# A change to a kernel

A Trainium2 kernel in Tile. Each change is traced through the code before it is run; then its result is given, and at the end why.

## The inputs

From the reference program:

~~~python
D_MODEL = 2048
BATCH = 1
SEQ = 256
DEPTH = 1
HEAD_DIM = 64
N_Q_HEADS = 16
N_KV_HEADS = 2
GQA_GROUP = N_Q_HEADS // N_KV_HEADS
ATTN_WIDTH = N_Q_HEADS * HEAD_DIM
KV_WIDTH = N_KV_HEADS * HEAD_DIM
WINDOW = 128
BLOCK = 128
MIX_WIDTH = D_MODEL
CONV_WIDTH = MIX_WIDTH - ATTN_WIDTH
CONV_GROUP_SIZE = 64
N_CONV_GROUPS = CONV_WIDTH // CONV_GROUP_SIZE
CONV_KERNEL = 31
IN_WIDTH = ATTN_WIDTH + 2 * KV_WIDTH + 2 * CONV_WIDTH
D_FF = 5632
LN_EPS = 1e-5
DEEPNORM_ALPHA = (2.0 * DEPTH) ** 0.25
DEEPNORM_BETA = (8.0 * DEPTH) ** -0.25
ATTN_SCALE = 1.0 / math.sqrt(HEAD_DIM)
kernel_name = "hymba_swa_sink_conformer_conv_macaron_deepnorm"
_drawn_inputs = setup_inputs
def setup_inputs(seed: int = 0) -> dict:
    key = jax.random.key(seed)
    ks = jax.random.split(key, 24)
    L = DEPTH
    nrm = lambda k, shape, s: jax.random.normal(k, shape, jnp.float32) * s
    gain = lambda k, n: 1.0 + nrm(k, (L, n), 0.02)
    return {
        "x": nrm(ks[0], (BATCH, SEQ, D_MODEL), 1.0),
        "ffn1_w_gate": nrm(ks[1], (L, D_MODEL, D_FF), D_MODEL ** -0.5),
        "ffn1_w_up": nrm(ks[2], (L, D_MODEL, D_FF), D_MODEL ** -0.5),
        "ffn1_w_down": nrm(ks[3], (L, D_FF, D_MODEL), D_FF ** -0.5 * DEEPNORM_BETA),
        "ln1_g": gain(ks[4], D_MODEL),
        "ln1_b": nrm(ks[5], (L, D_MODEL), 0.02),
        "w_in": nrm(ks[6], (L, D_MODEL, IN_WIDTH), D_MODEL ** -0.5),
        "b_in": nrm(ks[7], (L, IN_WIDTH), 0.02),
        "attn_sinks": nrm(ks[8], (L, N_Q_HEADS), 0.5),
        "conv_dw_w": nrm(ks[9], (L, CONV_KERNEL, CONV_WIDTH), CONV_KERNEL ** -0.5),
        "conv_dw_b": nrm(ks[10], (L, CONV_WIDTH), 0.02),
        "conv_ln_g": gain(ks[11], CONV_WIDTH),
        "conv_ln_b": nrm(ks[12], (L, CONV_WIDTH), 0.02),
        "w_out": nrm(ks[13], (L, MIX_WIDTH, D_MODEL), MIX_WIDTH ** -0.5 * DEEPNORM_BETA),
        "b_out": nrm(ks[14], (L, D_MODEL), 0.02),
        "ln2_g": gain(ks[15], D_MODEL),
        "ln2_b": nrm(ks[16], (L, D_MODEL), 0.02),
        "ffn2_w_gate": nrm(ks[17], (L, D_MODEL, D_FF), D_MODEL ** -0.5),
        "ffn2_w_up": nrm(ks[18], (L, D_MODEL, D_FF), D_MODEL ** -0.5),
        "ffn2_w_down": nrm(ks[19], (L, D_FF, D_MODEL), D_FF ** -0.5 * DEEPNORM_BETA),
        "ln3_g": gain(ks[20], D_MODEL),
        "ln3_b": nrm(ks[21], (L, D_MODEL), 0.02),
    }
def setup_inputs(seed=0):
    import zlib
    import numpy as np
    out = dict(_drawn_inputs(seed))
    spreads = {}
    factors = {'ln1_g': 2.81,
     'b_in': 6.866,
     'attn_sinks': 48.72,
     'conv_dw_b': 6.252,
     'conv_ln_g': 102.507,
     'conv_ln_b': 102.192,
     'b_out': 29.601,
     'ln2_g': 2.712,
     'ln2_b': 2.874,
     'ln3_g': 23.669,
     'ln3_b': 22.844,
     'ln1_b': 5.714}
    for name, (base, spread) in spreads.items():
        noise = np.random.default_rng([zlib.crc32(name.encode()), seed]).standard_normal(out[name].shape)
        drawn = base * np.exp(spread * noise) if base else spread * noise
        out[name] = __import__('jax').numpy.asarray(drawn.astype(out[name].dtype))
    for name, factor in factors.items():
        out[name] = (out[name] * factor).astype(out[name].dtype)
    return out
~~~

## The kernel

This version passes the check below. Parts that the changes do not touch are left out, as marked.

~~~python
import math
from contextlib import ExitStack
import concourse.bass as bass
import concourse.tile as tile
from concourse import mybir
from concourse._compat import with_exitstack
from concourse.masks import make_identity
F32 = mybir.dt.float32
F32R = mybir.dt.float32r
BF16 = mybir.dt.bfloat16
I32 = mybir.dt.int32
AF = mybir.ActivationFunctionType
ALU = mybir.AluOpType
AX = mybir.AxisListType
PSUM = bass.MemoryType.PSUM
P = 128
D = 2048
S = 256
DFF = 5632
KT = D // P
JT = DFF // P
PARTS = ((0, 16), (16, 32), (32, 44))
KINDS = ("SCCSCCCC", "SCCSCCCC", None)
BLOCKS = {"S": 7, "C": 4}
UP = (
    ((2, "C"), (3, "C"), (0, "S"), (4, "C"), (1, "S"), (5, "C"), (6, "C"), (7, "C")),
    ((0, "S"), (2, "C"), (3, "C"), (1, "S"), (4, "C"), (5, "C"), (6, "C"), (7, "C")),
)
SUMMED = (0, 1)
JG = 2
NC_ = D // 512
HD = 64
NT = 8
CK = 31
ALPHA = 2.0 ** 0.25
SCALE = 1.0 / math.sqrt(HD)
EPS = 1e-5
NEG = -1e30
RSQRT_SEED = float(0x5F3759DF)
RAW_BUFS = 4
RING = 8
LEAD = 7
SKEW = 6
BEHIND = 7
AHEAD = 1.2
PACE = 0.64
LAST = 8
BC = 6
ORDER = "ccqqccqqccqqcc"
CAP = 1.6
FILL = 4.0
CONV_AT = (1, 3, 1)
HB = 5
TURNS = 4
WARM = 15
POOL_FIRST = (2, 3)
POOL_SPLITS = range(8, 76)
ZB = 5
LN_AT = (
    {0: "z0 z1 z2 z3", 5: "t0 t1 | s0 s1", 6: "l t2 t3 | s2", 7: "l | s3", 8: "l", 9: "l"},
    {0: "z0 z1", 1: "l", 2: "l z2 z3", 3: "w", 6: "t0 t1 | s0", 7: "l t2 t3 | s1", 8: "l | s2", 9: "l | s3", 10: "l"},
)
ATT = ((1, 1, 3, 3, 6, 8, 9), (1, 2, 4, 4, 6, 8, 9))
ENGINES = {getattr(mybir.EngineType, e) for e in ("PE", "DVE", "Activation", "Pool", "SP")}
class Steps:
    def __init__(self, nc, pool, sources, head, pooled, xT, x_raw, xcat):
        self.nc, self.pool, self.sources, self.head, self.pooled = nc, pool, sources, head, pooled
        self.xT, self.x_raw, self.xcat = xT, x_raw, xcat
        self.loaded = self.open = self.whole = self.done = self.used = self.now = 0
        self.jobs, self.ready, self.pending, self.sets = [], {}, [], 0
        self.later, self.background, self.backlog = [], None, 0.0
        self.paced, self.soon = False, []
        self.most = len(sources)
        n = KT // 2
        self.order = [g * n + t for t in range(TURNS) for g in range(2)]
        self.order += [g * n + t for g in range(2) for t in range(TURNS, n)]
    def get_x(self, k0, nk):
        k = slice(k0, k0 + nk)
        src = self.xT[k0 // 2].rearrange("p (k n) -> p k n", k=2)
        self.nc.sync.dma_start(self.x_raw[:, k], src)
        self.jobs.append((None, self.x_raw[:, k], self.xcat[:, k]))
    def get(self, raw, n, at, width):
        src = self.sources[n][:, at : at + width] if n >= 4 else self.head[n, at // 512]
        self.nc.sync.dma_start(raw[:, at : at + width], src)
        self.jobs.append((n, raw[:, at : at + width], at))
    def raw(self):
        n = self.loaded
        self.loaded += 1
        self.open += 1
        return self.pool.tile([P, 1024], F32, tag="raw", name=f"raw{n}", bufs=RAW_BUFS)
# ... lines 91 to 111 left out
    def load_set(self, n):
        raws = [self.raw(), self.extra.tile([P, 1024], F32, tag="rawx", name=f"rawx{n}", bufs=2)]
        self.sets += 1
        self.loaded += 3
        for raw, src in zip(raws, self.sources[n][0]):
            self.nc.sync.dma_start(raw, src)
        for i, work in enumerate((self.zeroth, self.first, self.second, self.third)):
            self.jobs.append((n + i, raws, work))
    def upper(self, n, raw):
        pair = [self.pool.tile([P, 1024], F32R, tag=t, name=f"{t}{n}", bufs=RING) for t in ("hi", "lo")]
        raw = raw if isinstance(raw, list) else [raw]
# ... lines 123 to 126 left out
        def lower():
            for x_, hi, lo in parts:
                self.nc.vector.tensor_tensor(out=lo, in0=x_, in1=hi.bitcast(F32), op=ALU.subtract)
            self.vector(1.14 if len(raw) * w == 1024 else 0.6)
            self.ready[n] = pair
            while self.whole in self.ready:
                self.whole += 1
        return lower
    def flush(self, most=9):
        while most > 0 and self.pending:
            self.pending.pop(0)()
            most -= 1
    def sub(self, out, a, b):
        self.nc.vector.tensor_tensor(out=out, in0=a, in1=b, op=ALU.subtract)
        self.vector(0.6)
    def zeroth(self, n, raws):
        zero = self.upper(n, raws[0])
        self.flush()
        raws.append(zero)
    def first(self, n, raws):
        a, b = ([r[:, :512], r[:, 512:]] for r in raws[:2])
        t = [self.act.tile([P, 512], F32, tag="bc", name=f"sum{n}", bufs=BC) for _ in range(2)]
        raws.append(t)
        self.sub(t[0], b[0], a[0])
        self.sub(t[1], b[1], t[0])
        self.pending = [raws[2], self.upper(n, t)]
    def second(self, n, raws):
        b = [raws[1][:, :512], raws[1][:, 512:]]
        self.sub(b[0], b[1], b[0])
        self.pending.append(self.upper(n, raws[1]))
        self.flush(1)
    def third(self, n, raws):
        a1 = raws[0][:, 512:]
        self.sub(a1, a1, raws[3][1])
        three = self.upper(n, a1)
        self.flush(1)
        def ended():
            three()
            self.open -= 1
            self.sets -= 1
            self.load()
        self.pending.append(ended)
    def split(self):
        nc = self.nc
        if not self.jobs:
            return self.flush()
        n, raw, at = self.jobs.pop(0)
        if callable(at):
            at(n, raw)
            self.load()
        elif n is None:
            nc.scalar.copy(at[:, :, 0, :], raw)
            nc.vector.tensor_tensor(out=at[:, :, 1, :], in0=raw, in1=at[:, :, 0, :].bitcast(F32), op=ALU.subtract)
        elif self.paced and raw.shape[1] == 1024:
            lower = self.upper(n, raw)
            self.flush()
            self.jobs.pop(0)
            def ended():
                lower()
                self.open -= 1
                self.load()
            self.pending.append(ended)
        else:
            if n not in self.ready:
                self.ready[n] = [
                    self.pool.tile([P, 1024], F32R, tag=t, name=f"{t}{n}", bufs=RING) for t in ("hi", "lo")
                ]
            cols = slice(at, at + raw.shape[1])
            hi, lo = (t[:, cols] for t in self.ready[n])
            nc.scalar.copy(hi, raw)
            self.flush()
            eng = nc.gpsimd if n in self.pooled else nc.vector
            eng.tensor_tensor(out=lo, in0=raw, in1=hi.bitcast(F32), op=ALU.subtract)
            if eng is nc.vector:
                self.vector(1.16, 1.3)
            if cols.stop == 1024:
                self.whole = n + 1
        while self.jobs and self.jobs[0][0] == "free":
            self.jobs.pop(0)
            self.open -= 1
            self.load()
    def ahead(self, most):
        while most > 0 and self.jobs:
            n = self.jobs[0][0]
            if n is not None and n >= min(self.used + LEAD, self.done + RING, self.most):
                self.flush(most)
                break
            self.split()
            most -= 1
    def can(self):
        n = self.jobs[0][0] if self.jobs else None
        return bool(self.jobs) and (n is None or n < min(self.used + LEAD, self.done + RING, self.most))
    def pace(self, us, ending=False):
        self.tensor(us)
        while self.backlog < AHEAD and not ending:
            more = self.can() or self.pending
            if self.soon and (not more or self.whole - self.used >= 3):
                self.soon.pop(0)()
            elif self.can():
                self.split()
            elif self.pending:
                self.flush(1)
            else:
                break
    def drain(self):
        while self.soon:
            self.soon.pop(0)()
    def take(self):
        n = self.used
        self.used += 1
        while n >= self.whole:
            if self.pending:
                self.flush(1)
            else:
                self.split()
        return self.ready.pop(n)
    def release(self):
        self.done += 1
    def until(self, n=None):
        self.most = len(self.sources) if n is None else self.used + n
    def at(self, delay, work, after=False):
        self.later.append((self.now + delay, after, work))
    def vector(self, us, ready=0.0):
        self.backlog = max(self.backlog, ready) + us
    def tensor(self, us):
        self.backlog = max(0.0, self.backlog - us)
    def tick(self, us):
        self.tensor(us)
        if self.background is not None:
            self.background()
    def step(self, us=2.6):
        self.now += 1
        self.tensor(us)
        for after in (False, True):
            due = [x for x in self.later if x[0] <= self.now and x[1] == after]
            self.later = [x for x in self.later if not (x[0] <= self.now and x[1] == after)]
            for x in due:
                x[2]()
            if not after and not self.paced:
                self.drain()
                self.ahead(2)
        if self.background is not None:
            self.background()
@with_exitstack
# ... lines 271 to 273 left out
):
    nc = tc.nc
    const = ctx.enter_context(tc.tile_pool(name="const", bufs=1))
    small = ctx.enter_context(tc.tile_pool(name="small", bufs=4))
    wpool = ctx.enter_context(tc.tile_pool(name="wpool", bufs=1))
    act = ctx.enter_context(tc.tile_pool(name="act", bufs=1))
    dram = ctx.enter_context(tc.tile_pool(name="dram", bufs=2, space=bass.MemoryType.DRAM))
    psA = ctx.enter_context(tc.tile_pool(name="psA", bufs=2, space=PSUM))
    psB, psC = (ctx.enter_context(tc.tile_pool(name=n, bufs=2, space=PSUM)) for n in ("psB", "psC"))
    xcat = act.tile([P, KT, 2, S], F32R, tag="xcat", name="xcat0")
    sources = []
    def add_set(kind, both):
        sources.extend(both if kind == "C" else [(both, n) for n in range(4)])
    def down_order(n):
        half = n // 2
        order = [(c, t) for c in range(NC_) for t in range(half)]
        if n <= NT:
            return order
        return sorted(order, key=lambda x_: (x_[0] // 2, x_[0] < 2 and x_[1] >= half - 2, x_[0], x_[1]))
    def add_ffn(wu, wd):
        for (j0, j1), kinds in zip(PARTS, KINDS):
# ... lines 295 to 318 left out
    xt = act.tile([P, 2, D], F32, tag="xt", name="xt")
    st = Steps(nc, wpool, sources, head, pooled, xT, xt.rearrange("p b (k n) -> p (b k) n", n=S), xcat)
    st.load()
    ones = act.tile([P, 1024], BF16, tag="z", name="ones", bufs=ZB)
    nc.vector.memset(ones[:, :256], 1.0)
    idle = psA.tile([P, 2, 512], F32, tag="gu", name="idle")
    for _ in range(WARM):
        nc.tensor.matmul(idle[:, 0, :256], ones[:, :P], ones[:, :256], start=True, stop=True)
    ident = const.tile([P, P], F32, name="ident")
    make_identity(nc, ident)
    mask = const.tile([P, 3 * P], BF16, name="mask")
# ... lines 330 to 335 left out
    bias = const.tile([P, 26], F32, name="bias")
    cw_sb = const.tile([P, NT, CK], F32, name="cw_sb")
    cp_sb = const.tile([P, 3, NT], F32, name="cp_sb")
    psink = const.tile([P, NT, 2, 2], F32, name="psink")
    nsink = const.tile([P, NT, 2, 2], F32, name="nsink")
    def load_constants():
        nc.sync.dma_start(bias, b_in)
        nc.sync.dma_start(cw_sb, cw)
        nc.sync.dma_start(cp_sb, cpar)
        nc.sync.dma_start(
            psink, sinks.rearrange("t b h -> (t b h)").partition_broadcast(P).rearrange("p (t b h) -> p t b h", t=NT, b=2)
        )
        nc.gpsimd.tensor_scalar(out=nsink, in0=psink, scalar1=-1.0, scalar2=None, op0=ALU.mult)
        nc.gpsimd.tensor_scalar(out=bias[:, 18:], in0=bias[:, 18:], scalar1=0.5, scalar2=None, op0=ALU.mult)
        nc.gpsimd.tensor_scalar(out=cw_sb, in0=cw_sb, scalar1=0.5, scalar2=None, op0=ALU.mult)
    def load_tokens(b):
        nc.sync.dma_start(xt[:, b], x[b * P : (b + 1) * P, :])
        st.at(4, lambda: nc.scalar.mul(xt[:, b], xt[:, b], ALPHA))
    def row_chunk(r, c, name):
        t = act.tile([P, 512], F32, tag="bc", name=name, bufs=BC)
        nc.sync.dma_start(t, rows[r, c * 512 : (c + 1) * 512].partition_broadcast(P))
        return t
    waiting = []
    def settle():
        if waiting:
            waiting.pop(0)()
    def evacuate(ps, b, c, factor, stats, stay=False, at=0):
        width = ps.shape[1]
        x_ = xt[:, b, c * 512 + at : c * 512 + at + width]
        y = ps if stay else x_
        nc.vector.scalar_tensor_tensor(out=y, in0=ps, scalar=factor, in1=x_, op0=ALU.mult, op1=ALU.add)
        st.vector(0.66, 0.3)
        if stats is not None:
            settle()
            w = 512 * NC_ // stats[b].shape[1]
            for g in range(0, width, w):
                nc.vector.bn_stats(out=stats[b][:, (512 * c + at + g) // w, :], in_=y[:, g : g + w])
    def new_stats(name, parts=1):
        tiles = [small.tile([P, NC_ * (1 + b), 6], F32, tag=f"st{b}", name=f"{name}{b}", bufs=1) for b in range(2)]
        return [t[:, : NC_ * (parts if b else 1)] for b, t in enumerate(tiles)]
    def rsqrt(var, y, between=()):
        v = small.tile([P, 1], F32, tag="rs_v", name="rs_v")
        w = small.tile([P, 1], F32, tag="rs_w", name="rs_w")
        t = small.tile([P, 1], F32, tag="rs_t", name="rs_t")
# ... lines 380 to 390 left out
    def norm_to_features(b, stats, par, gcol, xc):
# ... lines 392 to 394 left out
        def turn(c):
            if c % 2 == 0:
                tps.append(psA.tile([P, 2, 4, P], F32, tag="gu", name=f"tp{b}_{c}"))
            tp = tps[c // 2][:, c % 2]
            for k in range(4):
                nc.tensor.transpose(tp[:, k], zs[c][:, k * P : (k + 1) * P], ident)
        def scale(c):
            tp = tps[c // 2][:, c % 2]
            k4, cols = slice(4 * c, 4 * c + 4), slice(b * P, (b + 1) * P)
            full = zs[c].rearrange("p (k n) -> p k n", k=4)
            for k in range(4):
                g, be = (lnp[:, gcol + n, 4 * c + k : 4 * c + k + 1] for n in range(2))
                nc.scalar.activation(full[:, k], tp[:, k], AF.Identity, scale=g, bias=be)
            nc.scalar.copy(xc[:, k4, 0, cols], full)
            waiting.append(lambda: nc.vector.tensor_tensor(
                out=xc[:, k4, 1, cols], in0=full, in1=xc[:, k4, 0, cols].bitcast(F32), op=ALU.subtract
            ))
        def centre(c):
            zs[c] = act.tile([P, 512], F32, tag="z", name=f"z{b}_{c}", bufs=ZB)
            nc.vector.scalar_tensor_tensor(
                out=zs[c], in0=xt[:, b, c * 512 : (c + 1) * 512], scalar=mv[:, 0:1],
                in1=rp.to_broadcast([P, 512]), op0=ALU.subtract, op1=ALU.mult,
            )
        parts = {"z": centre, "t": turn, "s": scale, "l": lambda c: settle(), "w": lambda c: st.until()}
        if b == 0:
            st.until(behind)
        nc.vector.bn_aggr(out=mv, in_=stats[b].rearrange("p c s -> p (c s)"))
        rsqrt(mv[:, 1:2], r, waiting)
        rp = (psB, psC)[b].tile([P, 512], F32, tag="acc", name=f"rp{b}")[:, 0:1]
        nc.vector.tensor_copy(rp, r)
        for at, plan in LN_AT[b].items():
            at += behind - SKEW if b == 1 and at >= SKEW else 0
            for late, names in enumerate(plan.split("|")):
                for name in names.split():
                    work = lambda part=parts[name[0]], c=int(name[1:] or 0): part(c)
                    work() if at == 0 else st.at(at, work, late == 1)
    def residuals(par, row, more, eng, start, every):
        def scale():
            for b in range(2):
                nc.vector.tensor_scalar(
                    out=par[:, b, 3:4], in0=par[:, b, 2:3], scalar1=ALPHA, scalar2=None, op0=ALU.mult
                )
                nc.vector.tensor_scalar(
                    out=par[:, b, 1:2], in0=par[:, b, 0:1], scalar1=par[:, b, 3:4], scalar2=-1.0,
                    op0=ALU.mult, op1=ALU.mult,
                )
        st.at(start, scale)
        for c in range(NC_):
            at = start + 1 + c * every
            def get(c=c, at=at):
                g, be = row_chunk(row, c, f"rg{row}_{c}"), row_chunk(row + 1, c, f"rb{row}_{c}")
                bo = row_chunk(more, c, f"ro{row}_{c}") if more is not None else None
                ys = [xt[:, b, c * 512 : (c + 1) * 512] for b in range(2)]
                def on(out, a, b_, op):
                    def work():
                        eng.tensor_tensor(out=out, in0=a, in1=b_, op=op)
                        if eng is nc.vector:
                            st.vector(0.6)
                    return (lambda: st.soon.append(work)) if st.paced else work
                work = [lambda: nc.scalar.mul(be, be, ALPHA)]
                if more is not None:
                    work.append(on(be, be, bo, ALU.add))
                for b in range(2):
                    work.append(lambda b=b: nc.scalar.activation(
                        ys[b], ys[b], AF.Identity, scale=par[:, b, 3:4], bias=par[:, b, 1:2]
                    ))
# ... lines 461 to 464 left out
    def norm_to_rows(b, stats, par, gb, store, kept):
# ... lines 466 to 469 left out
        def parts(c):
            at = 0
            for y in ins[c]:
                yield y, slice(at, at + y.shape[1])
                at += y.shape[1]
        def scaled(c):
            for y, cols in parts(c):
                nc.vector.scalar_tensor_tensor(
                    out=y, in0=y, scalar=mv[:, 0:1], in1=gb[c][0][:, cols], op0=ALU.subtract, op1=ALU.mult
                )
        def last(c):
            for y, cols in parts(c):
                nc.vector.scalar_tensor_tensor(
                    out=ys[c][:, cols], in0=y, scalar=r, in1=gb[c][1][:, cols], op0=ALU.mult, op1=ALU.add
                )
            store(b, c, ys[c], nc.sync)
        if b == 0:
            scaled(0)
            rsqrt(mv[:, 1:2], r, [lambda c=c: scaled(c) for c in range(1, NC_)])
        else:
            s = small.tile([P, 1], F32, tag="rs_v", name="rs_s")
            w = small.tile([P, 1], F32, tag="rs_w", name="rs_w")
            t = small.tile([P, 1], F32, tag="rs_t", name="rs_t")
            y = small.tile([P, 1], F32, tag="rs_y", name="rs_y")
# ... lines 494 to 511 left out
    def mm3(ps, s_hi, s_lo, m_hi, m_lo, start, stop):
        nc.tensor.matmul(ps, s_hi, m_hi, start=start, stop=False)
        nc.tensor.matmul(ps, s_hi, m_lo, start=False, stop=False)
        nc.tensor.matmul(ps, s_lo, m_hi, start=False, stop=stop)
    def block(x_, k, b):
        return x_[:, k, b * P : (b + 1) * P] if x_.shape[2] == S else x_[:, 2 * k + b]
    def token_mm(ps, lhs, k0, t, nk, b, w):
        for q in range(2):
            k = 2 * t + q
            x_ = [block(y, k0 + k, b) for y in lhs]
            n = slice(q * 512, (q + 1) * 512)
            mm3(ps, *x_, w[0][:, n], w[1][:, n], k == 0, k == nk - 1)
    def token_mm_part(ps, lhs, t, nk, b, w, low):
        for q in range(2):
            k = 2 * t + q
            at = (slice(None), k, slice(b * P, (b + 1) * P))
            n = slice(q * 512, (q + 1) * 512)
            if low:
                nc.tensor.matmul(ps, lhs[1][at], w[0][:, n], start=False, stop=k == nk - 1)
            else:
                nc.tensor.matmul(ps, lhs[0][at], w[0][:, n], start=k == 0, stop=False)
                nc.tensor.matmul(ps, lhs[0][at], w[1][:, n], start=False, stop=False)
    def token_group(xc, skew):
        lhs = (xc[:, :, 0, :], xc[:, :, 1, :])
        ps = [(psB, psC)[b].tile([P, 512], F32, tag="acc", name=f"grp{b}") for b in range(2)]
        held = []
# ... lines 538 to 558 left out
    def first_groups(xc, done, begun):
        lhs = (xc[:, :, 0, :], xc[:, :, 1, :])
        both = [[p.tile([P, 512], F32, tag="acc", name=f"grp{b}") for b, p in enumerate((psB, psC))]]
        gu = psA.tile([P, 2, 512], F32, tag="gu", name="grp")
# ... lines 563 to 596 left out
    def begin(ps, lhs, w):
        for i, (x_, y) in enumerate(((0, 0), (1, 0), (0, 1))):
            for b in range(2):
                nc.tensor.matmul(
                    ps[b], lhs[x_][:, 0, b * P : (b + 1) * P], w[y][:, :512], start=i == 0, stop=False
                )
    def tokens_by_pairs(lhs, k0, nk, factor):
        half = nk // 2
        for c in range(NC_):
            sums = [psB.tile([P, 512], F32, tag="acc", name=f"acc{b}") for b in range(2)]
# ... lines 607 to 620 left out
    def tokens_by(lhs, k0, nk, factor, stats, finish, kept=None, lag=0):
# ... lines 622 to 624 left out
        held, sums, halves = [], {}, []
        for n, (c, t) in enumerate(order):
            if t == 0:
                sums[c] = [psB.tile([P, 512], F32, tag="acc", name="acc0")]
                if kept is not None and c in (1, 2):
                    gu = psA.tile([P, 2, 512], F32, tag="gu", name="acc1")
                    sums[c].append(gu[:, 0])
                    halves.append(gu[:, 1, :256])
                else:
                    sums[c].append(psC.tile([P, 512], F32, tag="acc", name="acc1"))
                if kept is not None and c > 0:
                    kept[1, c] = [sums[c][1]] if c < NC_ - 1 else halves
            w = st.take()
# ... lines 638 to 642 left out
            while len(held) > behind:
                c1, t1, w1 = held.pop(0)
                token_mm(sums[c1][1], lhs, k0, t1, nk, 1, w1)
                st.release()
            if t == half - 1 and not held:
                evacuate(sums[c][1], 1, c, factor, stats, kept is not None and c > 0)
            if n == len(order) - 1 and skew:
                finish(0)
            st.step()
        for n, (c, t, w) in enumerate(held):
            if kept is not None and n == skew - 2:
                for h, ps in enumerate(halves):
                    for _, t, w in held[n:]:
# ... lines 656 to 664 left out
                break
            ends = kept is not None and n == skew - 3
            token_mm(sums[c][1], lhs, k0, t, 2 * t + 2 if ends else nk, 1, w)
            if ends:
                evacuate(sums[c][1], 1, c, factor, None)
            st.release()
            if t == half - 1:
                evacuate(sums[c][1], 1, c, factor, stats, kept is not None and c > 0)
            if n == skew - 1:
                finish(1)
            st.step()
    def by_sums(kinds, blocks, out, shared):
        one, seven = (p.tile([P, 512], F32, tag="acc", name="sum") for p in (psB, psC))
        mid = psA.tile([P, 2, 512], F32, tag="gu", name="sum")
        two, four = (p.tile([P, 512], F32, tag="acc", name="sum") for p in (psB, psC))
        end = psA.tile([P, 2, 512], F32, tag="gu", name="sum")
        bank = {1: one, 7: seven, 5: mid[:, 0], 6: mid[:, 1], 2: two, 4: four, 3: end[:, 0], 0: end[:, 1]}
        final = kinds.rindex("S")
        uses = {k: kinds.count("S") for k in (1, 5, 6, 7)}
        uses |= {k: kinds.count("S") + 2 * kinds.count("C") for k in (2, 3, 4)} | {0: 2 * kinds.count("C")}
        left, ending = dict(uses), [False]
        def product(k, x_, w, half):
            cols = slice(half * 512, (half + 1) * 512)
            left[k] -= 1
            mm3(bank[k], *x_, w[0][:, cols], w[1][:, cols], left[k] == uses[k] - 1, left[k] == 0)
            st.pace(PACE, ending[0])
        for n, kind in enumerate(kinds):
            if kind == "S":
                at = lambda name, n=n: blocks(n, name)
                u = [st.take() for _ in range(2)]
                product(1, at("11"), u[0], 0)
                product(5, at("S1"), u[1], 0)
                product(6, at("S2"), u[1], 1)
                u.append(st.take())
                product(7, at("S3"), u[2], 0)
                st.step(0)
                product(2, at("12"), u[0], 1)
                st.release()
                st.release()
                u.append(st.take())
                product(4, at("22"), u[3], 0)
                product(3, at("S4"), u[2], 1)
                st.release()
                st.release()
                if n == final:
                    st.drain()
                    shared(bank)
                st.step(0)
                continue
            for i, (p, q) in enumerate(((2, 4), (3, 0))):
                w = st.take()
                for k, row, at in ((p, "1", (0, i)), (q, "2", (1, i))):
                    ending[0] = n == len(kinds) - 1 and k in (3, 0)
                    for half in range(2):
                        product(k, blocks(n, row + "12"[half]), w, half)
                    if n == len(kinds) - 1 and i == 0:
                        out(at, bank[k])
                if n == len(kinds) - 1 and i == 1:
                    for k, at in ((p, (0, i)), (q, (1, i))):
                        out(at, bank[k])
                st.release()
                st.step(0)
    def down_by_sums(hh, hl, kinds, factor):
# ... lines 728 to 732 left out
        def blocks(t, name):
            n = firsts[t] + places[kinds[t]].index(name)
            return hh[:, n], hl[:, n]
        for c in range(0, NC_, 2):
            ys = {(i, j): xt[:, 1 - i, (c + j) * 512 : (c + j + 1) * 512] for i in range(2) for j in range(2)}
            def add(out, ps, other):
                nc.vector.scalar_tensor_tensor(out=out, in0=ps, scalar=factor, in1=other, op0=ALU.mult, op1=ALU.add)
                st.vector(0.62, 0.3)
            def plus(y, t):
                nc.vector.tensor_tensor(out=y, in0=y, in1=t, op=ALU.add)
                st.vector(0.6)
            def shared(bank, ys=ys):
                tmp = [act.tile([P, 512], F32, tag="z", name="part", bufs=ZB) for k in range(4)]
                nc.scalar.mul(tmp[0], bank[1], factor)
                add(tmp[1], bank[6], tmp[0])
                add(tmp[3], bank[5], tmp[1])
                add(ys[1, 1], bank[5], ys[1, 1])
                add(tmp[2], bank[7], tmp[1])
                for n, (at, k) in enumerate((((0, 0), 0), ((0, 1), 3), ((1, 0), 2), ((1, 1), 2))):
                    st.soon.append(lambda y=ys[at], t=tmp[k]: plus(y, t))
            by_sums(kinds, blocks, lambda at, ps, ys=ys: add(ys[at], ps, ys[at]), shared)
    def ffn(xc, tag, skew, begun, prepare, finish, kept=None):
        with tc.tile_pool(name=f"ffn{tag}", bufs=2) as pool:
            st.extra, st.act = pool, act
            lhs = (xc[:, :, 0, :], xc[:, :, 1, :])
            xs = pool.tile([P, len(SUMMED), 2, 4, P], F32R, tag="xs", name="xs", bufs=1)
            def sums_of(n):
                k = 2 * SUMMED[n]
                full = act.tile([P, 2, 2, P], F32, tag="z", name="full", bufs=ZB)
                part = act.tile([P, 4, P], F32, tag="z", name="sums", bufs=ZB)
                both = [x_[:, k : k + 2].bitcast(F32) for x_ in lhs]
                nc.vector.tensor_tensor(
                    out=full.rearrange("p k b n -> p k (b n)"), in0=both[0], in1=both[1], op=ALU.add
                )
                block_sums(part, [full[:, 0, 0], full[:, 0, 1], full[:, 1, 0], full[:, 1, 1]])
                nc.scalar.copy(xs[:, n, 0], part)
                nc.vector.tensor_tensor(out=xs[:, n, 1], in0=part, in1=xs[:, n, 0].bitcast(F32), op=ALU.subtract)
            def block_sums(out, x_):
                for o, y, z, op in (
                    (out[:, 0], x_[0], x_[2], ALU.add), (out[:, 2], x_[1], x_[0], ALU.subtract),
                    (out[:, 1], out[:, 0], x_[1], ALU.subtract), (out[:, 3], x_[3], out[:, 1], ALU.subtract),
                ):
                    nc.vector.tensor_tensor(out=o, in0=y, in1=z, op=op)
                    st.vector(0.2)
            def up_blocks(t, name):
                if name[0] == "S":
                    return [xs[:, SUMMED.index(t), i, int(name[1]) - 1] for i in range(2)]
                k, b = 2 * t + int(name[1]) - 1, 2 - int(name[0])
                return [x_[:, k, b * P : (b + 1) * P] for x_ in lhs]
            for part, ((j0, j1), kinds) in enumerate(zip(PARTS, KINDS)):
# ... lines 783 to 785 left out
                hh, hl = (pool.tile([P, count, P], F32R, tag=t, name=f"{t}{part}", bufs=1) for t in ("hh", "hl"))
                gated = []
                def gate(g, b, ps, sl):
                    if not gated:
                        gated.append(pool.tile([P, 4, 4, 2, 32], F32, tag="ht", name="ht"))
                    f = slice(2 * (g % 2), 2 * (g % 2) + 2)
                    sides = [x_.rearrange("p (f j n) -> p f j n", f=2, j=4) for x_ in (sl, ps[:, JG * P :])]
                    nc.vector.tensor_tensor(out=gated[0][:, f, :, b], in0=sides[0], in1=sides[1], op=ALU.mult)
                    st.vector(0.33)
                def group(g, ps):
                    for b in range(2):
                        sl = act.tile([P, JG * P], F32, tag="z", name="sl", bufs=ZB)
                        nc.scalar.activation(sl, ps[b][:, : JG * P], AF.Silu)
                        gate(g, b, ps[b], sl)
                    if g % 2:
                        turn(g // 2, gated.pop())
                def turn(g, ht, hh=hh, hl=hl, kinds=kinds):
                    hr = pool.tile([P, 4, 2 * P], F32, tag="ht", name="hr")
                    nc.vector.transpose(hr.rearrange("p f n -> p (f n)"), ht.rearrange("p f j b n -> p (f j b n)"))
                    st.vector(1.25)
                    far = dram.tile([4, 32, 4, 2 * P], F32, tag="far", name="far")
                    for t in range(4):
                        nc.gpsimd.dma_start(far[:, :, t].rearrange("f r n -> r f n"), hr[32 * t : 32 * t + 32])
                    hf = pool.tile([P, 8 * P], F32, tag="ht", name="hf")
                    nc.gpsimd.dma_start(hf, far.rearrange("f r t n -> (f r) (t n)"))
                    def parted(at, src):
                        hi, lo = (x_[:, at : at + src.shape[1]] for x_ in (hh, hl))
                        if len(src.shape) == 4:
                            hi, lo = (x_.rearrange("p k (t i) -> p k t i", t=4) for x_ in (hi, lo))
                        nc.scalar.copy(hi, src)
                        nc.vector.tensor_tensor(out=lo, in0=src, in1=hi.bitcast(F32), op=ALU.subtract)
                        st.vector(src.shape[1] * 0.13 + 0.08)
                    def split(hf, t):
                        full = hf.rearrange("p (t k i) -> p k t i", t=4, k=8)
                        if kinds is None:
                            return parted(8 * g + 4 * t, full[:, 4 * t : 4 * t + 4])
                        kind = kinds[2 * g + t]
                        at = sum(BLOCKS[k] for k in kinds[: 2 * g + t])
                        some = full[:, 4 * t : 4 * t + 4]
                        if kind == "C":
                            return parted(at, some)
                        sums = act.tile([P, 4, P], F32, tag="z", name="sums", bufs=ZB)
                        view = sums.rearrange("p k (t i) -> p k t i", t=4)
                        block_sums(view, [some[:, k] for k in range(4)])
                        parted(at, some[:, 1:])
                        parted(at + 3, sums)
                    st.at(6, lambda: st.soon.extend([lambda t=t: split(hf, t) for t in range(2)]))
                def pair(g, ups):
                    tmp, places = [], {(0, 0): 0, (0, 1): 2, (1, 0): 1, (1, 1): 3}
                    def add(out, ps, other):
                        nc.vector.tensor_tensor(out=out, in0=ps, in1=other, op=ALU.add)
                        st.vector(0.62, 0.3)
                    def shared(bank):
                        tmp.extend(act.tile([P, 512], F32, tag="z", name="part", bufs=ZB) for k in range(4))
                        nc.scalar.copy(tmp[0], bank[1])
                        add(tmp[1], bank[6], tmp[0])
                        add(tmp[2], bank[5], tmp[1])
                        add(tmp[1], bank[7], tmp[1])
                        add(tmp[3], bank[5], tmp[1])
                    def out(at, ps):
                        y = tmp[places[at]]
                        add(y, ps, y)
                        nc.scalar.activation(y[:, : JG * P], y[:, : JG * P], AF.Silu)
                    def gates():
                        for at, k in places.items():
                            gate(g + at[1], 1 - at[0], tmp[k], tmp[k][:, : JG * P])
                        turn((g - j0 // JG) // 2, gated.pop())
                    by_sums("".join(kind for _, kind in ups), lambda n, name: up_blocks(ups[n][0], name), out, shared)
                    st.at(1, lambda: st.soon.insert(0, gates))
                g = j0 // JG
                if part == 0:
                    if xc is xcat:
                        first_groups(xc, group, lambda: [
                            st.at(2 * m + 1, lambda m=m: sums_of(m), True) for m in range(len(SUMMED))
                        ])
                        begun()
                    else:
                        group(0, token_group(xc, skew))
                        begun()
                        for m in range(len(SUMMED)):
                            st.at(2 * m + 2, lambda m=m: sums_of(m), True)
                        group(1, token_group(xc, 0))
                    g = 2
                st.paced = True
                while g < j1 // JG:
                    pair(g, UP[g > 2])
                    g += 2
                if kinds is not None:
                    down_by_sums(hh, hl, kinds, 0.5)
                    continue
                st.paced = False
                st.at(6, lambda: prepare(pool))
                stats = new_stats(f"st{tag}", 1 if kept is None else 2)
                tokens_by((hh, hl), 0, n, 0.5, stats, lambda b: finish(b, stats), kept)
    def params(name):
        return small.tile([P, 2, 4], F32, tag=name, name=name, bufs=1)
    lnp = const.tile([P, 4, KT], F32, name="lnp")
    const.tile([P, 40], F32, name="fill")
    def begun1():
        load_constants()
        nc.sync.dma_start(lnp, ln_cols)
        for b in range(2):
            st.at(24 + 8 * b, lambda b=b: load_tokens(b))
    x1 = act.tile([P, KT, 2, S], F32R, tag="xcat", name="xcat1")
    par1, par2, par3 = params("par1"), params("par2"), params("par3")
    ffn(xcat, "1", 0, begun1, lambda pool: None, lambda b, s: norm_to_features(b, s, par1, 0, x1))
    x2 = mixer(tc, nc, locals())
    rows3, kept = [], {}
    eps = small.tile([P, 1], F32, tag="eps", name="eps", bufs=1)
    nc.gpsimd.memset(eps, EPS)
    def prepare3(pool):
        nc.scalar.activation(small.tile([P, 1], F32, tag="rs_v", name="rs_s"), eps, AF.Sqrt)
        for c in range(NC_):
            g = act.tile([P, 512], F32, tag="z", name=f"g3{c}", bufs=ZB)
            nc.sync.dma_start(g, rows[5, c * 512 : (c + 1) * 512].partition_broadcast(P))
            rows3.append((g, row_chunk(6, c, f"b3{c}")))
    def store(b, c, y, queue):
        queue.dma_start(out[b * P : (b + 1) * P, c * 512 : (c + 1) * 512], y)
    ffn(
        x2, "2", BEHIND, lambda: residuals(par2, 3, None, nc.vector, 12,10), prepare3,
        lambda b, s: norm_to_rows(b, s, par3, rows3, store, kept), kept,
    )
def mixer(tc, nc, env):
    act, small, st = env["act"], env["small"], env["st"]
# ... lines 910 to 914 left out
    with tc.tile_pool(name="mix", bufs=1) as pool:
        mh = pool.tile([P, 2 * NT, S], F32R, name="mh")
        ml = pool.tile([P, 2 * NT, S], F32R, name="ml")
        cv = pool.tile([P, NT, S], F32, name="cv")
        bk = act.tile([P, 512], F32, tag="bc", name="bk", bufs=BC)
        nc.sync.dma_start(bk, env["b_tok"].partition_broadcast(P))
        grp = env["token_group"](x1, SKEW)
        kvq = pool.tile([P, 2, 512], F32, name="kvq")
        kT = pool.tile([P, S], F32, name="kT")
        qTs = {t: pool.tile([P, S], F32, tag="qT", name="qT", bufs=3) for t in range(2)}
# ... lines 925 to 927 left out
        def turn_first():
            tq = psA.tile([P, 2, 512], F32, tag="gu", name="tq")
# ... lines 930 to 938 left out
            for i in range(2):
                st.at(1, lambda i=i: attend(i))
        st.at(1, turn_first)
        env["residuals"](env["par1"], 0, 2, nc.gpsimd, 3, 8)
        def features(ps):
            for half in range(2):
                w = st.take()
                for narrow in range(2):
                    for q in range(8):
# ... lines 948 to 951 left out
                        else:
                            nc.tensor.matmul(ps, w[0][:, n], x1[:, k], start=k == 0, stop=False)
                        if q == 4 and not narrow:
                            st.tick(1.13)
                st.release()
                if half == 0:
                    st.step(1.64)
        def joined(ps, out, bias_col=None):
            part = pool.tile([P, S], F32, tag="sg", name="part", bufs=2)
            nc.scalar.copy(part, ps[:, S:])
            taps(FILL)
            if bias_col is None:
                nc.vector.tensor_tensor(out=out, in0=ps[:, :S], in1=part, op=ALU.add)
            else:
                nc.vector.scalar_tensor_tensor(
                    out=out, in0=ps[:, :S], scalar=bias_col, in1=part, op0=ALU.add, op1=ALU.add
                )
            st.vector(0.45, 0.9)
        hcs = [pool.tile([P, CK - 1 + S], F32, name=f"hc{i}") for i in range(HB)]
# ... lines 971 to 973 left out
        def start(lane, i, hc, taps_, ends):
            acc = psC.tile([P, 512], F32, tag="acc", name="conv")[:, :S]
            last = len(taps_) - 1 if ends else None
            lane.extend((k, n == 0, n == last, i, hc, acc) for n, k in enumerate(taps_))
            return acc
        def fill(lane, other):
            if todo:
                i, hc = todo.pop(0)
                starts.append(i)
                start(lane, i, hc, range(CK), True)
            elif len(starts) == NT and len(other) > 3:
                half = [x_[0] for x_ in other[:-1]][len(other) // 2 :]
                i, hc = other[0][3:5]
                other[:] = [x_ for x_ in other if x_[0] not in half]
                acc = start(lane, i, hc, half, False)
                starts.append(lambda: nc.vector.tensor_tensor(out=cv[:, i], in0=acc, in1=cv[:, i], op=ALU.add))
        def taps(cap=CAP):
            for lane, other in zip(lanes, lanes[::-1]):
                if not lane:
                    fill(lane, other)
            active = [lane for lane in lanes if lane]
            while active and st.backlog < cap:
                for lane in active:
                    tap(*lane.pop(0))
                st.vector((0.52, 0.82)[len(active) - 1])
                active = [lane for lane in active if lane]
            if not any(lanes) and len(starts) > NT:
                starts.pop()()
        def tap(k, first, last, i, hc, acc):
            out, x_, w = cv[:, i] if last else acc, hc[:, k : k + S], cw_sb[:, i, k : k + 1]
            if not first:
                nc.vector.scalar_tensor_tensor(out=out, in0=x_, scalar=w, in1=acc, op0=ALU.mult, op1=ALU.add)
            elif k == 0:
                nc.vector.tensor_scalar(
                    out=out, in0=x_, scalar1=w, scalar2=cp_sb[:, 0, i : i + 1], op0=ALU.mult, op1=ALU.add
                )
            else:
                nc.vector.tensor_scalar(out=out, in0=x_, scalar1=w, scalar2=None, op0=ALU.mult)
        def gate(i, ps):
            sg = pool.tile([P, S], F32, tag="sg", name="sg", bufs=2)
            joined(ps, ps[:, :S])
            nc.scalar.activation(sg, ps[:, :S], AF.Tanh, bias=bias[:, 18 + i : 19 + i], scale=0.5)
            return sg
        def glu(i, ps, sg):
            hc = hcs[i % HB]
            joined(ps, ps[:, :S], bias[:, 10 + i : 11 + i])
            nc.vector.scalar_tensor_tensor(
                out=hc[:, CK - 1 :], in0=sg, scalar=1.0, in1=ps[:, :S], op0=ALU.add, op1=ALU.mult
            )
            st.vector(0.42)
            todo.append((i, hc))
        spans = [slice(0, P), slice(P, 3 * P)]
        def attend(i):
            qT = qTs.pop(i)
            sc = psA.tile([P, 2, 512], F32, tag="gu", name="sc")
# ... lines 1029 to 1034 left out
            nm = small.tile([P, 2, 2], F32, tag="nm", name="nm")
            sm = small.tile([P, 2, 2], F32, tag="sm", name="sm")
            pr = pool.tile([P, 2, 3 * P], F32, tag="pr", name="pr", bufs=2)
            pT = pool.tile([P, 2, 3 * P], F32, tag="pT", name="pT", bufs=2)
# ... lines 1039 to 1055 left out
            def exps():
                for h in range(2):
                    for b in range(2):
                        nc.scalar.activation(
                            pr[:, h, spans[b]], sc[:, h, spans[b]], AF.Exp, bias=nm[:, b, h : h + 1], scale=SCALE,
                            accum_out=sm[:, b, h : h + 1],
                        )
                nc.scalar.activation(se, sk, AF.Exp)
            def shares():
                nc.vector.tensor_tensor(out=sm, in0=se, in1=sm, op=ALU.add)
                nc.vector.reciprocal(sm, sm)
                st.vector(0.4, 0.5)
            def divide():
                for h in range(2):
                    for b in range(2):
                        nc.scalar.mul(pr[:, h, spans[b]], pr[:, h, spans[b]], sm[:, b, h : h + 1])
            def turn():
                tp = psA.tile([P, 2, 512], F32, tag="gu", name="tp")
                for h in range(2):
                    for n in range(3):
                        nc.tensor.transpose(
                            tp[:, h, n * P : (n + 1) * P], pr[:, h, n * P : (n + 1) * P], ident
                        )
                nc.scalar.copy(pT, tp[:, :, : 3 * P])
                st.tensor(0.7)
                tps.append(tp)
            def values():
                o = tps[0][:, :, 3 * P :]
                st.tensor(0.9)
                rows = [slice(h * HD, (h + 1) * HD) for h in range(2)]
                for n, (ob, vb, start, stop) in enumerate(((0, 0, True, True), (1, 0, True, False), (1, 1, False, True))):
                    for h, r in enumerate(rows):
                        nc.tensor.matmul(o[r, ob], v[vb][:, r], pT[:, h, n * P : (n + 1) * P], start=start, stop=stop)
            def keep():
                o = tps[0][:, :, 3 * P :]
                m = [x_[:, i].rearrange("p (b n) -> p b n", b=2) for x_ in (mh, ml)]
                nc.scalar.copy(m[0], o)
                nc.vector.tensor_tensor(out=m[1], in0=o, in1=m[0].bitcast(F32), op=ALU.subtract)
                st.vector(0.4, 1.0)
# ... lines 1095 to 1098 left out
        st.background = taps
        nconv, nq = 0, 2
        for kind in ORDER:
            ps = psB.tile([P, 512], F32, tag="acc", name=f"in_{kind}")
            features(ps)
            if kind == "c":
                sg = gate(nconv, ps)
                st.step(1.13)
                ps = psB.tile([P, 512], F32, tag="acc", name="in_a")
# ... lines 1108 to 1110 left out
            else:
                qTs[nq] = pool.tile([P, S], F32, tag="qT", name="qT", bufs=3)
                joined(ps, qTs[nq], bias[:, nq : nq + 1])
                st.at(4 - 2 * (nq % 2), lambda i=nq: attend(i))
                nq += 1
            st.step(1.13)
        while st.later and any(x_[0] - st.now < 12 for x_ in st.later):
            st.step(0)
        def channel_norm(b):
            tk = psA.tile([P, 2, 512], F32, tag="gu", name="tk")
            cst = small.tile([P, 2, 6], F32, tag="cst", name="cst")
            mv = small.tile([P, 2], F32, tag="mv", name=f"cmv{b}")
            r = small.tile([P, 1], F32, tag="cr", name=f"cr{b}")
# ... lines 1124 to 1127 left out
            def normed():
                for c in range(2):
                    nc.vector.bn_stats(out=cst[:, c], in_=tk[:, c])
                nc.vector.bn_aggr(out=mv, in_=cst.rearrange("p c s -> p (c s)"))
                env["rsqrt"](mv[:, 1:2], r)
                for c in range(2):
                    nc.vector.tensor_scalar(
                        out=cv[:, 4 * c : 4 * c + 4, blk[b]], in0=tk[:, c].rearrange("p (i n) -> p i n", i=4),
                        scalar1=mv[:, 0:1], scalar2=r, op0=ALU.subtract, op1=ALU.mult,
                    )
            def swish():
                zt = psA.tile([P, 2, 512], F32, tag="gu", name="zt")
                for i in range(NT):
                    nc.tensor.transpose(zt[:, i // 4, (i % 4) * P : (i % 4 + 1) * P], cv[:, i, blk[b]], ident)
                for c in range(2):
                    sw = act.tile([P, 4, P], F32, tag="z", name="sw", bufs=ZB)
# ... lines 1144 to 1154 left out
        def conv_end():
            if any(lanes) or todo:
                return taps()
            st.background = None
            channel_norm(0)
            st.at(CONV_AT[2], lambda: channel_norm(1))
        st.background = conv_end
        env["tokens_by_pairs"]((mh, ml), 0, NT, 1.0)
        while st.background is not None:
            st.step()
        while any(x_[0] - st.now < 8 for x_ in st.later):
            st.step()
        stats = env["new_stats"]("stm")
        x2 = act.tile([P, KT, 2, S], F32R, tag="xcat", name="xcat2")
        tokens_by(
            (mh, ml), NT, NT, 1.0, stats, lambda b: env["norm_to_features"](b, stats, env["par2"], 2, x2), lag=1
        )
    return x2
# ... lines 1173 to 1176 left out
    def cols(w, n):
        return halves(w.reshape(KT, P, n, P).transpose(2, 1, 0, 3).reshape(n, P, KT * P))
    def halves(w):
        return w.reshape(w.shape[:-1] + (2, 1024)).swapaxes(-2, -3)
    def rows_of(w):
        n = w.shape[0] // (4 * P)
        m = w.shape[1] // 512
        return w.reshape(n, 4, P, m, 512).transpose(3, 0, 2, 1, 4).reshape(m, n, P, 2048)
    def steps_of(w):
        return halves(rows_of(w))
    def turned(w):
        return w.reshape(JT // 4, 4, 4, 32, D).swapaxes(1, 2).reshape(DFF, D)
    def up(g, u):
        both = [w.reshape(D, JT // JG, 1, JG * P) for w in (g, u)]
        return steps_of(np.concatenate(both, axis=2).reshape(D, 2 * DFF))
# ... lines 1192 to 1232 left out
def kernel(**inputs):
# ... lines 1234 to 1238 left out
    for name, a in _layout(inputs).items():
        a = np.ascontiguousarray(a)
        arrays[f"in_{name}"] = a
        args.append(nc.dram_tensor(f"in_{name}", a.shape, mybir.dt.from_np(a.dtype), kind="ExternalInput").ap())
    args.append(nc.dram_tensor("out_0", (S, D), F32, kind="ExternalOutput").ap())
# ... lines 1244 to 1249 left out
~~~

## The check

Each version is built for the chip and then run in the instruction-level simulator with its race detector on. The run must end, and the outputs must be finite and agree with the reference within bounds. A version can fail by a data race, a semaphore race, a deadlock, NaN or inf, wrong values, a read of memory that it has not written, or a refusal by the build. The simulator fills memory that was never written with NaN and refuses most reads of bytes that still belong to an earlier tile. Tile gives a tile its slot at its first write; tiles of one tag take their slots in the order in which the code first writes them, while other ready work may be reordered; a deadlock over slots is found when the kernel is built.

## Change 1, to the kernel above

~~~diff
--- before.py
+++ after.py
@@ -23,10 +23,10 @@
 KINDS = ("SCCSCCCC", "SCCSCCCC", None)
 BLOCKS = {"S": 7, "C": 4}
 UP = (
-    ((2, "C"), (3, "C"), (0, "S"), (4, "C"), (1, "S"), (5, "C"), (6, "C"), (7, "C")),
-    ((0, "S"), (2, "C"), (3, "C"), (1, "S"), (4, "C"), (5, "C"), (6, "C"), (7, "C")),
+    ((3,'C'),(4,'C'),(0,'S'),(5,'C'),(1,'S'),(6,'C'),(2,'S'),(7,'C')),
+    ((0,"S"),(3,"C"),(1,"S"),(4,"C"),(2,"S"),(5,"C"),(6,"C"),(7,"C")),
 )
-SUMMED = (0, 1)
+SUMMED = (0, 1, 2)
 JG = 2
 NC_ = D // 512
 HD = 64
~~~

### Trace

1. The diff, hunk by hunk.
 - `UP[0]` becomes C3 C4 S0 C5 S1 C6 S2 C7. `UP[1]` becomes S0 C3 S1 C4 S2 C5 C6 C7. This alters the operand order, the weight order, the PSUM counts in `by_sums` and the index `final`.
 - `SUMMED` becomes `(0, 1, 2)`. `xs` goes from 2 to 3 entries, and `sums_of` is queued three times, taking tag "z" slots.

2. Does `xs` still fit? It grows from 2·2·4·128·4 = 8192 to 12288 bytes. The ffn pool holds rawx 8192, xs 12288, hh and hl 2·38·512 = 38912, and ht 8192, a total of 67584. The mixer's pool opens in the same place after ffn1's pool closes: mh and ml 32768, cv 8192, kvq 4096, kT 1024, qT 3072, hc at least 5720, sg 2048, pr and pT 12288. That is at least 69208. The mixer is already the larger peak, over the same outer pools, so the extra 4096 bytes do not raise the maximum.

3. Is every block named once? Both rows hold t = 0..7 exactly once, S for 0, 1, 2. `SUMMED.index(2)` gives 2, inside `xs`. The weight order comes from `add_ffn` and `_layout`, which are partly left out. Whether they follow `UP` cannot be read here.

4. Is `xs[:, 2]` written before its read? In ffn1 `sums_of(2)` is queued at begun+5. In pair g=2 each C makes two `step(0)` calls and each S two. S0 starts after 4 steps, S1 after 8, S2 after 12. The sums are due at 1, 3 and 5 at the latest after the pair starts, if `begun` ran by then. The call inside `first_groups` is left out, but the printed sequence ends `first_groups` before `pair`. In ffn2 they are due at 2, 4, 6, starting before group 1. Closed by `st.at(2 * m + 2, ...)` and `self.later` running directly in `step`, not through `soon`.

5. Are x features 4 and 5 there for `sums_of(2)`? In ffn2 `token_group` precedes `begun` and is the whole-K group. In ffn1 `order` takes t = 0..3 first, so t=2 is the third take; five steps after any `begun` lies past that. The loading lines are left out, but the order supports it.

6. PSUM groups with 3 S and 5 C. `uses`: banks 1, 5, 6, 7 get 3; banks 2, 3, 4 get 3+10 = 13; bank 0 gets 10. The run gives S one each to 1..7 and C two halves each to 2, 4, 3, 0, matching. `start` falls on the first and `stop` on the last product of each bank. The eight banks are separate, so no start flag clears another group's bits, as the Trainium skill's PSUM page warns. `shared` runs at `final` (6 or 4), after bank 7, 6, 5, 1 have had their third product.

7. Tag "z", five slots. `shared` takes four; a `split` of kind S takes one and uses it at once. Could old `tmp` tiles block the new four? `st.drain()` stands before `shared(bank)`, and the earlier pair's `gates` are in `soon` since the first step. Closed.

8. Raw tiles and ring. Sets now come closer: S C S. An S takes four, releases two, takes the fourth and releases two, so used−done never exceeds 4 of `RING` 8. `rawx` has two slots and `ended` lowers `sets`. The gate in `load` is left out; `take` goes on flushing and splitting until the set completes.

9. Are hh and hl written before `down_by_sums` reads them? `gates` for pair g=6 enters `soon` at down step 1; its splits come 6 steps later. Tiles 6 and 7 are read after step 12. If only the drain at index 3 (after step 7) ran the gates, splits would be due at step 13, too late. So `pace` must pop them by about step 5, when `self.whole - self.used >= 3` or nothing more can be split. An S costs 1.14+2.34+1.74+1.2 = 6.42 us of backlog against 7·0.64 = 4.48; a C costs 2.28 against 5.12. `UP[1]` still ends in three Cs, 15.36 us against 6.84, leaving room to split most of the down S ahead. Down S and C give 9.6 us, then another C 5.12. The lead of three is reached there if about two tiles are ready at entry. This looks met, though not proved.

10. Ring "ht", two slots. `gates` of pair 4 drain at the latest after step 9 of pair 6, splits due at step 15 of 16. `soon.insert(0, gates)` could then put the next `hr` ahead of splits that free `hf`. The splits do not depend on that `hr`, and other ready work may be reordered. A residual risk only if pacing starves.

11. Values: the third S uses the same hi/lo three-product scheme, so the added rounding is small; the Trainium skill does not give the bound.

12. Weighing: no certain fault follows. The riskiest new access is `xs[:, 2]`, closed by the step counts of step 4. What remains is pacing (steps 9, 10) and the unseen weight layout. A pass is forecast, with a late hh read or a slot deadlock as alternatives.

Verdict before the run: it passes the check (chance of passing: 70 in 100).

### Result

The version deadlocked.

~~~text
DeadlockException: Deadlock detected!
Tile hr_1483 (needed by I-1484, InstStreamTranspose from kernel.py::804) is waiting for a slot of tag 'ht' of pool 'ffn1' (bufs=2); all of that tag's slots are held by hf_1118, ht_1478.
Tile raw81_1508 (needed by I-1509, InstDMACopy from kernel.py::84) is waiting for a slot of tag 'raw' of pool 'wpool' (bufs=4); all of that tag's slots are held by raw77_1390, raw78_1402, raw79_1455, raw80_1470.
If the tiles on a line above must be live at the same time, raise bufs= for their tag or give some of them another tag.
  line 1244, in kernel: with tile.TileContext(nc) as tc:
~~~

## Trying a fix

The transpose into `hr_1483` needs an "ht" slot; `ht_1478`, its source, holds one, `hf_1118` the other. Step 10 named this order but dismissed it. `raw81` belongs to pair 6, so pair 2's `turn` likely waited for pair 4's drain, after step 9; its splits entered `soon` at step 15. Three S sets left `pace` too little room to pop them. At step 1 of pair 6 `st.soon.insert(0, gates)` put the next `hr` before them. Their Vector subtractions follow the blocked transpose; so, likely, do those that free raw77 to raw80, which `raw81_1508` needs. The third S in `UP` set this off. A repair must keep queue order and bound both delays: the same starvation would put tiles 6 and 7 of `hh` in `soon` at down step 13, after tile 6's first read. `pair` and `turn` are where both waits start.

~~~diff
--- before.py
+++ after.py
@@ -831,4 +831,5 @@
                         parted(at + 3, sums)
                     st.at(6, lambda: st.soon.extend([lambda t=t: split(hf, t) for t in range(2)]))
+                    st.at(7, st.drain)
                 def pair(g, ups):
                     tmp, places = [], {(0, 0): 0, (0, 1): 2, (1, 0): 1, (1, 1): 3}
@@ -852,5 +853,6 @@
                         turn((g - j0 // JG) // 2, gated.pop())
                     by_sums("".join(kind for _, kind in ups), lambda n, name: up_blocks(ups[n][0], name), out, shared)
-                    st.at(1, lambda: st.soon.insert(0, gates))
+                    st.at(1, lambda: st.soon.append(gates))
+                    st.at(4, st.drain)
                 g = j0 // JG
                 if part == 0:
~~~

`gates` now run by step 4 and their splits by step 11, before the next pair's `gates` at step 17 and before down tile 6 is read after step 12. Appending also keeps older splits first. At step 11 four "z" tiles may be live, and a split of kind S adds one, five of five. Earlier drains only emit work already queued. The left-out loading gate and any second slot cycle remain the risk; a pass is more likely. Chance of passing: 77 in 100.

The patched version passed the check.

The pass confirms that the reordered and bounded emission suffices; no chip run was made. It cures the fault for the check and keeps all three sums. Append and the two drains were not tested apart. "must keep queue order and bound both delays" asks too much: to avoid this deadlock it is enough that the splits are written before the next `gates`. By count `st.at(1, gates)` would do that too, since the splits would enter `soon` at step 7 and the drain after step 9 would emit them. The late `hh` read was never shown, and "too little room" is a guess. Part of the pacing is given up.

## Why change 1 failed

The message gives the wait and the holders of the slots; the order of emission is read from the code. A slot is freed only after its holder's last readers. Where those are written behind the write that waits for the slot, on the same engine, and no other slot of the tag comes free, the build gets past only if the scheduler brings them forward. Before the change the drain came after step 7 of a pair, so splits entered `soon` at 13 and eight paced products followed. Now none follow step 15 in that pair: its last four have `ending[0]` true. The next pair runs four paced products before its first step, and these could still have emitted the splits, but nothing makes them do so. The older order had room, not a guarantee. That the build stopped at the splits of pair 2 is inferred from `raw81` and these counts; the message names no pair.

On a chip. The build stops while the instructions are being ordered, so no program exists and nothing reaches a chip.

The trace in hindsight. Step 10 reached the place and rated it too low. It saw that `st.soon.insert(0, gates)` could put `hr` first, then reduced this to a residual risk because "other ready work may be reordered". It assumed, unchecked, that later splits would be scheduled past a transpose lacking a slot; the result shows they were not. Its count for pairs 4 and 6 is right, but the same count already holds one pair earlier, where the build most likely stopped.

What was missing is printed: `ending[0] = n == len(kinds) - 1 and k in (3, 0)` switches off the loop `while self.backlog < AHEAD and not ending`. Splits queued at step 15 therefore wait for the next pair. If its first four products do not emit them, its first step inserts the earlier pair's gates in front.

Step 9's late-`hh` worry was left unproved and no run shows it. The patched version bounds it: `gates` are emitted by down step 4 and the splits by step 11.

Two smaller counts were off without deciding anything. Step 8 has an S take four before it releases two; the code takes three, releases two, takes the fourth and releases two, so its bound of 4 still holds. Step 5 calls t=2 the third take; the printed `order` visits both groups at each t, so t=2 first stands fifth in it.

To carry over. When a reordering moves the point where deferred work is drained, count the steps until a tile's last deferred readers are emitted, and compare with the emission of the next tile that needs its slot. Do not rely on the scheduler to bring readers forward past a write that waits for their slot.
